# A change to a kernel

A Trainium2 kernel in raw Bass. Each change is traced through the code before it is run; then its result is given, and at the end why.

## The inputs

From the reference program:

~~~python
D_MODEL = 1024
BATCH = 1
SEQ = 256
DEPTH = 2
CHUNK = 64
N_META = 16
N_PAD = CHUNK - N_META
N_MIXERS = 2
RMS_EPS = 1e-6
L2_EPS = 1e-6
GDN_QK_HEADS = 8
GDN_V_HEADS = 16
GDN_HEAD_DIM = 128
GDN_CONV = 4
GDN_KEY_DIM = GDN_QK_HEADS * GDN_HEAD_DIM
GDN_VAL_DIM = GDN_V_HEADS * GDN_HEAD_DIM
GDN_QKV_DIM = 2 * GDN_KEY_DIM + GDN_VAL_DIM
GDN_IN = GDN_QKV_DIM + GDN_VAL_DIM + 2 * GDN_V_HEADS
ML_HEADS = 4
ML_QK_DIM = 128
ML_V_DIM = 256
ML_GATE_CAP = 15.0
ML_QK_TOT = ML_HEADS * ML_QK_DIM
ML_V_TOT = ML_HEADS * ML_V_DIM
ML_IN = 2 * ML_QK_TOT + 2 * ML_V_TOT + 2 * ML_HEADS
FFN_DIM = 2816
FFN_CONV = 3
N_GDN_LAYERS = (DEPTH + 1) // 2
N_ML_LAYERS = DEPTH // 2
CONV_WIDTH = 512
CONV_K = 3
SWA_HEADS = 8
SWA_KV_HEADS = 2
SWA_HEAD_DIM = 64
WINDOW = 128
SWA_BLOCK = 128
GLA_HEADS = 4
GLA_DK = 64
GLA_DV = 128
GLA_GATE_RANK = 16
GLA_GATE_TAU = 16.0
GLA_CHUNK = 64
MLA_HEADS = 4
MLA_Q_RANK = 256
MLA_KV_RANK = 128
MLA_NOPE = 64
MLA_ROPE = 32
MLA_V = 128
MLA_BLOCK = 128
def setup_inputs(seed=0):
    out = dict(first_inputs(seed))
    for name, value in second_inputs(seed + 1).items():
        if name != "x":
            out[name + "_2"] = value
    return out
def setup_inputs(seed=0):
    import zlib
    import numpy as np
    out = dict(_drawn_inputs(seed))
    spreads = {}
    factors = {'ev_sinks_2': 8.0,
     'od_gla_w_gate_2': 3.784,
     'od_gla_b_gate_2': 8.0,
     'od_gla_norm_g_2': 8.0,
     'od_mla_q_norm_g_2': 8.0,
     'od_mla_kv_norm_g_2': 8.0}
    for name, (base, spread) in spreads.items():
        noise = np.random.default_rng([zlib.crc32(name.encode()), seed]).standard_normal(out[name].shape)
        drawn = base * np.exp(spread * noise) if base else spread * noise
        out[name] = __import__('jax').numpy.asarray(drawn.astype(out[name].dtype))
    for name, factor in factors.items():
        out[name] = (out[name] * factor).astype(out[name].dtype)
    return out
~~~

## The kernel

This version passes the check below. Parts that the changes do not touch are left out, as marked.

~~~python
from contextlib import ExitStack
import numpy as np
import concourse.bass as bass
from concourse import mybir
from concourse.alu_op_type import AluOpType as ALU
F32 = mybir.dt.float32
F32R = mybir.dt.float32r
ACT = mybir.ActivationFunctionType
AX = mybir.AxisListType.X
P = 128
D = 1024
KC = D // P
N_META, SEQ = 16, 256
T1 = N_META + SEQ
T2 = SEQ
# ... lines 16 to 18 left out
GK, GV, GD = 8, 16, 128
CHUNKS = ((0, T1 % P), (T1 % P, P), (T1 % P + P, P))
NCH, HEAD_T = len(CHUNKS), T1 % P
LEVELS = [1 << s for s in range(1, HEAD_T.bit_length() - 1)]
NF = NCH - 1
GROWS = 48
# ... lines 25 to 30 left out
FF = 2816
FC = FF // P
# ... lines 33 to 35 left out
SLOTS = 4
AHEAD = 3
BLOCK = 8 * P
class Steps:
# ... lines 40 to 44 left out
    def mark(self, name):
        self.seen += 1
        base, turns = self.loop or (0, 1)
        self.table[name] = (base, self.seen, turns)
        return self.sem, 1
    def repeat(self, turns):
        return _Repeat(self, turns)
    def at(self, name, i=None):
        if not self.counted and name not in self.table:
            return self.sem, 1
        base, seen, turns = self.table[name]
        per_turn = self.table.get(("per turn", base), 0)
        if i is None:
            return self.sem, base + (turns - 1) * per_turn + seen
        return self.sem, i * per_turn + (base + seen)
# ... lines 60 to 64 left out
        self.base = s.seen
# ... lines 66 to 95 left out
          ("ev_in", "tiles", 18), ("ev_out", "wide", 8), ("up2", "tiles", 44), ("down2", "wide", 22),
          ("od_in", "tiles", 17), ("od_out", "wide", 8), ("up3", "tiles", 44), ("down3", "wide", 22)]
FIRST_BLOCK, _n = {}, 0
for _name, _kind, _count in PHASES:
    FIRST_BLOCK[_name] = _n
# ... lines 101 to 103 left out
def constants():
# ... lines 105 to 124 left out
    cols = np.arange(GROWS)[None]
# ... lines 126 to 142 left out
def lay_out(a):
# ... lines 144 to 148 left out
    def ffn(gate, up, down):
# ... lines 150 to 214 left out
    hs = np.concatenate([a["meta_tokens"], a["x"][0]], 0).T.reshape(KC, P, T1).transpose(1, 0, 2)
    return {name: np.ascontiguousarray(v) for name, v in dict(
        stream=stream, params=params, consts=constants(), mla=mla, hs=hs.reshape(P, -1)).items()}
SHAPES = dict(stream=(NBLOCKS, P, BLOCK), params=(P, NPARAM), consts=(P, NCONST), mla=(P, 2304),
              hs=(P, KC * T1))
def build(nc, stream, params, consts, mla, hs_in, out, table):
    ctx = ExitStack()
    def sb(name, shape):
        return ctx.enter_context(nc.sbuf_tensor(name, shape, F32))
    def sem(name):
        return ctx.enter_context(nc.semaphore(name))
    def shared(name, shape, other, other_shape):
        with nc.sbuf_tensor(name, shape, F32) as first:
            pass
        return first, ctx.enter_context(nc.sbuf_tensor(other, other_shape, F32R))
    raw = sb("raw", [P, SLOTS, BLOCK])
    whi = ctx.enter_context(nc.sbuf_tensor("whi", [P, SLOTS, BLOCK], F32R))
    wlo = ctx.enter_context(nc.sbuf_tensor("wlo", [P, SLOTS, BLOCK], F32R))
    par = sb("par", [P, NPARAM])
    con = sb("con", [P, NCONST])
    hs = sb("hs_sb", [P, KC, T1])
    xf, xs = shared("xf", [P, 2 * KC, T1], "xs", [P, 2 * KC, T1])
    y = sb("y", [P, KC, T1])
    sq = sb("sq", [P, KC, T1])
    rs, rsr = shared("rs", [P, 2, T1], "rsr", [P, 2, T1])
# ... lines 240 to 245 left out
    big, hf = shared("big", [P, 48, T1], "hf", [P, 48, T1])
    mix = sb("mix", [P, KC, T1])
    cv = sb("cv", [P, 8, T1])
    work = sb("work", [P, WORK])
    bank = [ctx.enter_context(nc.psum_tensor(f"bank{i}", [P, 512], F32)) for i in range(8)]
    def pv(name, k=0, n=1, rows=P):
        lo = AT[name][0] + k
        return par[0:rows, lo:lo + n]
# ... lines 254 to 256 left out
    ones, ident = cn("ones"), cn("ident")
# ... lines 258 to 260 left out
    block_loaded = [sem(f"block_loaded{s}") for s in range(SLOTS)]
# ... lines 262 to 264 left out
    bank_free = sem("bank_free")
# ... lines 266 to 268 left out
    def S(phase, engine):
        key = f"{phase}_{engine}"
        if key not in steps:
            steps[key] = Steps(sem(key), table, key)
        return steps[key]
    def sp_stream(sp):
        sp.dma_start(hs[:, :, :], hs_in.rearrange("p (c t) -> p c t", t=T1)).then_inc(hs_loaded, 16)
# ... lines 276 to 280 left out
        with sp.Fori(0, rounds - 1) as r:
            for s in range(SLOTS):
                sp.wait_ge(block_split, r * SLOTS + (s + 1))
                sp.dma_start(raw[:, s, :], stream[(r + 1) * SLOTS + s]).then_inc(block_loaded[s], 16)
        for n in range(rounds * SLOTS, NBLOCKS):
            sp.wait_ge(block_split, n - SLOTS + 1)
            sp.dma_start(raw[:, n % SLOTS, :], stream[n]).then_inc(block_loaded[n % SLOTS], 16)
    def split_hi(act, n, i=0):
        s = n % SLOTS
        act.wait_ge(block_loaded[s], i * (16 * 8 // SLOTS) + 16 * (n // SLOTS + 1))
        if n >= SLOTS:
            act.wait_ge(block_used, i * 8 + (n - SLOTS + 1))
        nc.scalar.activation(whi[:, s, :], raw[:, s, :], ACT.Copy).then_inc(hi_split, 1)
    def split_lo(dve, n, i=0):
        s = n % SLOTS
        dve.wait_ge(hi_split, i * 8 + (n + 1))
        nc.vector.tensor_tensor(wlo[:, s, :], raw[:, s, :], whi[:, s, :].bitcast(F32), ALU.subtract).then_inc(block_split, 1)
    def fourth(phase):
        return FIRST_BLOCK[phase] + AHEAD
    def split_all(engine, split, phase, lo=0, count=None):
        b0 = FIRST_BLOCK[phase] + AHEAD + lo
        n = min(count or COUNT[phase] - lo, NBLOCKS - b0)
        if n >= 16:
            with engine.Fori(0, n // 8) as i:
                for j in range(8):
                    split(engine, b0 + j, i)
        for j in range(n // 8 * 8 if n >= 16 else 0, n):
            split(engine, b0 + j)
    def three(out_, slot, c, hi, lo, start, stop):
        w = slice(c * P, (c + 1) * P)
        nc.tensor.matmul(out_, whi[:, slot, w], hi, start=start, stop=False)
        nc.tensor.matmul(out_, whi[:, slot, w], lo, start=False, stop=False)
# ... lines 313 to 319 stand in the diff
                w = slice(k * P, (k + 1) * P)
                pe.wait_ge(*S("norm", "act").at(f"{name}_hi{k}"))
                for j in range(AHEAD):
                    o, s = rhs_out(g0 + j, phase), (b0 + j) % SLOTS
# ... lines 324 to 337 stand in the diff
            g = g0 + j
# ... lines 339 to 345 stand in the diff
            with pe.Fori(0, turns) as i:
                for j in range(AHEAD, AHEAD + 8):
                    tile(j, i)
        for j in range(AHEAD + turns * 8, n):
            tile(j)
    def width(phase):
# ... lines 352 to 359 stand in the diff
        else:
            engine.wait_ge(block_used, used_after(phase))
# ... lines 362 to 368 stand in the diff
            lo = n + k if i is None else i * 8 + (n + k)
            pe.wait_ge(block_split, (0 if i is None else i * 8) + (b0 + k + 1))
            ready(pe, k, i)
            for m in range(8):
# ... lines 373 to 379 stand in the diff
        if n == 22:
            rows(0)
            with pe.Fori(0, 2) as i:
                for k in range(1, 9):
                    rows(k, i)
            for k in range(17, 22):
                rows(k)
        else:
            for k in range(n):
                rows(k)
    def pe_sum(pe, name, g, src, T):
        pe.wait_ge(bank_free, g + 1)
        for m in range(KC):
# ... lines 393 to 401 stand in the diff
        pe_sum(pe, name, g, lambda m: sq[:, m, :], T1)
    def pre_act(act, name, g, ready, meanwhile=lambda: None):
        for m in range(KC):
            ready(act, m)
            nc.scalar.activation(sq[:, m, :], hs[:, m, :], ACT.Square).then_inc(*S("norm", "act").mark(f"{name}_{m}"))
        meanwhile()
        act_scale(act, name, g, rs[:, 0, :], T1, D, eps_1)
        pre_act_hi(act, name)
    def pre_dve(dve, name, row):
        dve.wait_ge(*S("norm", "act").at(f"{name}_scale"))
        for m in range(KC):
            nc.vector.scalar_tensor_tensor(y[:, m, :], hs[:, m, :], pv("norm_w", row * KC + m), rs[:, 0, :],
                                           ALU.mult, ALU.mult).then_inc(*S("norm", "dve").mark(f"{name}_x{m}"))
        for m in range(KC):
            dve.wait_ge(*S("norm", "act").at(f"{name}_hi{m}"))
            nc.vector.tensor_tensor(xs[:, KC + m, :], y[:, m, :], xs[:, m, :].bitcast(F32), ALU.subtract
                                    ).then_inc(*S("norm", "dve").mark(f"{name}_lo{m}"))
    def pre_act_hi(act, name):
        for m in range(KC):
            act.wait_ge(*S("norm", "dve").at(f"{name}_x{m}"))
            nc.scalar.activation(xs[:, m, :], y[:, m, :], ACT.Copy).then_inc(*S("norm", "act").mark(f"{name}_hi{m}"))
    def mix_act(act, name, src, n, ready):
        ready(act)
        for k in range(n):
            nc.scalar.activation(hf[:, k, 0:src(k).shape[1]], src(k), ACT.Copy).then_inc(*S("norm", "act").mark(f"{name}_hi{k}"))
    def mix_dve(dve, name, src, n, ready):
        ready(dve)
        for k in range(n):
            T = src(k).shape[1]
            dve.wait_ge(*S("norm", "act").at(f"{name}_hi{k}"))
# ... lines 432 to 478 stand in the diff
        for m in range(AHEAD + 2, KC):
            scaled(m)
        dve.wait_ge(bank_free, 8 + g)
# ... lines 482 to 526 stand in the diff
            nc.vector.tensor_tensor(xs[:, KC + m, 0:T2], X(m), xs[:, m, 0:T2].bitcast(F32), ALU.subtract
                                    ).then_inc(*S("norm", "dve").mark(f"{name}_lo{m}"))
        for m in range(KC):
            add_y(dve, post, m)
            if m:
                lo(m - 1)
        lo(KC - 1)
        split_lo(dve, fourth("ev_in"))
    def last_act(act, post, name):
        for m in range(KC):
            act.wait_ge(*S("norm", "dve").at(f"{post}_h{m}"))
# ... lines 538 to 556 stand in the diff
                    ins.then_inc(*steps_.mark(f"{tag}_{tap}{a}"))
    CONV0, _c = {}, 0
    for name, n in (("gdn_in", 32), ("up0", 44), ("up1", 44), ("up2", 44), ("up3", 44)):
        CONV0[name] = _c
        _c += n
    def pairs(engine, pair, steps_=None):
        with ExitStack() as loop:
            i = loop.enter_context(engine.Fori(0, 5))
            if steps_:
                loop.enter_context(steps_.repeat(5))
# ... lines 567 to 570 left out
    def ffn_tiles(f, g0, j, i, base):
        t = 2 * j + base
        if f < 2:
            lo = AT[f"ffn{f}"][0]
            W = par[:, lo:lo + 176].rearrange("p (t k) -> p t k", k=4)
            w = [W[:, i * 8 + (t + a) if i is not None else t + a, :] for a in range(2)]
        else:
            w = [None] * 2
        return [(bank[(g0 + t + a) % 8], 2 * j + a, w[a]) for a in range(2)]
    TAIL = 4
    w_bias = head_v[:, 0:8]
    def ffn_act(act, f, g0):
        st, v, b0, c0 = S("ffn", "act"), S("ffn", "dve"), FIRST_BLOCK[f"up{f}"], CONV0[f"up{f}"]
        def pair(j, i, base):
            t, ii = base + 2 * j, 0 if i is None else i
            tiles = ffn_tiles(f, g0, j, i, base)
            split_hi(act, b0 + t + TAIL, ii)
            act.wait_ge(conv_taken, ii * 8 + (c0 + t + 2))
# ... lines 589 to 598 stand in the diff
                    wb = w_bias[:, 2 * j + a:2 * j + a + 1]
                    act.wait_ge(*v.at(f"u{f}_{base}_{j}{a}", i))
                    nc.scalar.activation(wb, tiles[a][0][:, T2:T2 + 1], ACT.Copy).then_inc(*st.mark(f"wb{f}_{base}_{j}{a}"))
                    if a == 0:
                        act.wait_ge(*st.at(f"wb{f}_{base}_{j}0", i))
                        nc.scalar.activation(cv[:, 2 * j, 0:T2], tiles[0][0][:, 0:T2], ACT.Silu, bias=wb).then_inc(*st.mark(f"silu{f}_{base}_{j}"))
                        split_hi(act, b0 + t + 1 + TAIL, ii)
        pairs(act, pair, st)
    def ffn_dve(dve, f, g0):
        st, a_, b0 = S("ffn", "dve"), S("ffn", "act"), FIRST_BLOCK[f"up{f}"]
        T = T1 if f < 2 else T2
        dve.wait_ge(*S("norm", "act").at(f"pre{2 * f + 1}_scale" if f < 2 else f"ln{2 * f - 4}v_scale"))
        def pair(j, i, base):
            t, ii = base + 2 * j, 0 if i is None else i
# ... lines 613 to 625 stand in the diff
                dve.wait_ge(*a_.at(f"wb{f}_{base}_{j}1", i))
                nc.vector.scalar_tensor_tensor(cv[:, 2 * j + 1, 0:T2], tiles[1][0][:, 0:T2], w_bias[:, 2 * j + 1:2 * j + 2], cv[:, 2 * j, 0:T2],
# ... lines 628 to 643 stand in the diff
            nc.gpsimd.tensor_copy(hi, h).then_inc(*st.mark(f"hi{f}_{base}_{j}"))
            pool.wait_ge(*st.at(f"hi{f}_{base}_{j}", i))
            nc.gpsimd.tensor_tensor(lo, h, hi.bitcast(F32), ALU.subtract).then_inc(conv_taken, 2)
        pairs(pool, pair, st)
    def ffn_ready(f):
        def ready(pe, k, i):
            c = 8 + CONV0[f"up{f}"] + 2 * (k + 1)
            pe.wait_ge(conv_taken, c if i is None else i * 16 + c)
        return ready
    G, _g = {}, 0
    for name, n in (("pre0", 1), ("gdn_g", 1), ("gdn_in", 32), ("gdn_out", 8), ("post0", 1), ("pre1", 1), ("up0", 44), ("down0", 8),
                    ("post1", 1), ("pre2", 1), ("ml_in", 13), ("ml_out", 8), ("post2", 1), ("pre3", 1), ("up1", 44),
                    ("down1", 8), ("post3", 1),
                    ("ev_in", 6), ("ev_out", 8), ("lm0", 1), ("lv0", 1), ("up2", 44), ("down2", 8), ("lm1", 1), ("lv1", 1),
                    ("od_in", 17), ("od_out", 8), ("lm2", 1), ("lv2", 1), ("up3", 44), ("down3", 8), ("lm3", 1), ("lv3", 1)):
        G[name] = _g
        _g += n
    def used_after(phase):
        return FIRST_BLOCK[phase] + COUNT[phase]
    at = lambda ap, c: ap[:, CHUNKS[c][0]:CHUNKS[c][0] + CHUNKS[c][1]]
# ... lines 664 to 668 left out
    FULL = slice(HEAD_T, T1)
# ... lines 670 to 689 left out
    c_tmp, st = early[:, 768:800], early[:, 800:804]
# ... lines 691 to 700 left out
    G_tok, bias, el, eG, gt = (tabs[:, NCH * GROWS + n * NCH * GV:NCH * GROWS + (n + 1) * NCH * GV] for n in range(5))
# ... lines 702 to 713 left out
        for n, (lo, m) in enumerate(cols):
# ... lines 715 to 720 left out
    def gdn_gates_act(act):
        g, a_ = G["gdn_g"], S("gdn", "act")
# ... lines 723 to 725 left out
        A(row_x, bank[g % 8][0:GROWS, 0:T1], ACT.Identity, bias=rows("gdn_dt"), scale=rows("gdn_sign")).then_inc(bank_free, 1)
        act.wait_ge(bank_free, 8 + g + 1)
        A(row_t, row_x, ACT.Abs).then_inc(*a_.mark("abs"))
        A(rows("gdn_a_log"), rows("gdn_a_log"), ACT.Exp).then_inc(*a_.mark("ea"))
        act.wait_ge(*a_.at("abs"))
        A(row_t, row_t, ACT.Exp, scale=-1.0).then_inc(*a_.mark("e"))
        act.wait_ge(*a_.at("e"))
        A(row_t, row_t, ACT.Ln, bias=1.0).then_inc(*a_.mark("softplus"))
# ... lines 734 to 736 left out
    def gdn_gates_dve(dve):
        v, a_ = S("gdn", "dve"), S("gdn", "act")
        dve.wait_ge(*a_.at("softplus"))
        nc.vector.scalar_tensor_tensor(row_t, row_x, 0.0, row_t, ALU.max, ALU.add).then_inc(*v.mark("sp"))
        dve.wait_ge(*v.at("sp"))
        nc.vector.tensor_scalar(row_t, row_t, pv("gdn_a_log", rows=GROWS), -1.0, ALU.mult, ALU.mult).then_inc(*v.mark("rows"))
    def gdn_squares_pool(pool):
        pl, c0 = S("gdn", "pool"), CONV0["gdn_in"]
        pool.wait_ge(*S("gates", "pe").at("gdn0"))
        for t in range(2 * GK):
            pool.wait_ge(conv_taken, 8 + c0 + t + 1)
            dst = (y, sq)[t // GK][:, t % GK, :]
            nc.gpsimd.tensor_tensor(dst, big[:, t, :], big[:, t, :], ALU.mult).then_inc(*pl.mark(f"sq{t}"))
    def gdn_in_tiles(j, i):
        lo = AT["gdn_conv"][0]
        W = par[:, lo:lo + 128].rearrange("p (t k) -> p t k", k=4)
        return [(bank[(G["gdn_in"] + 2 * j + a) % 8], 2 * j + a, W[:, i * 8 + (2 * j + a), :]) for a in range(2)]
    def gdn_in_dve(dve):
        st_, g0, b0 = S("gin", "dve"), G["gdn_in"], FIRST_BLOCK["gdn_in"]
        dve.wait_ge(bank_free, 8 + g0)
# ... lines 757 to 761 left out
    def gdn_in_act(act):
        st_, g0, b0, c0 = S("gin", "act"), G["gdn_in"], FIRST_BLOCK["gdn_in"], CONV0["gdn_in"]
        with act.Fori(0, 4) as i, st_.repeat(4):
            for j in range(4):
# ... lines 766 to 771 left out
                act.wait_ge(bank_free, i * 8 + (8 + g0 + 2 * j + 2))
                for a in range(2):
                    nc.scalar.activation(big[:, i * 8 + (2 * j + a), :], cv[:, 2 * j + a, :], ACT.Silu).then_inc(conv_taken, 1)
# ... lines 775 to 788 left out
    def gdn_pe(pe):
        m, v, a_, pl = S("gdn", "pe"), S("gdn", "dve"), S("gdn", "act"), S("gdn", "pool")
        mm, tr = nc.tensor.matmul, nc.tensor.transpose
        first = lambda c: slice(CHUNKS[c][0], CHUNKS[c][0] + P)
# ... lines 793 to 798 left out
        for k in range(GK):
            pe.wait_ge(*pl.at(f"sq{GK + k}"))
# ... lines 801 to 807 left out
        for c, (lo, n) in enumerate(CHUNKS):
# ... lines 809 to 849 left out
        for k in range(GK):
# ... lines 851 to 859 left out
            if k > 1:
                pe.wait_ge(*a_.at(f"D{k - 2}"))
# ... lines 862 to 876 left out
            if k == 1:
                pe.wait_ge(*v.at("st"))
                pe.wait_ge(*a_.at("ckk"))
                mm(bank[2][:, 256:258], cn("later"), st[:, 0:2], start=True, stop=True).then_inc(*m.mark("cH"))
# ... lines 881 to 926 left out
        last.then_inc(*m.mark("cv"))
# ... lines 928 to 1041 left out
        def squares(g, heads):
            for h in heads:
                pe.wait_ge(*a_.at(f"sq{h}"))
# ... lines 1045 to 1081 left out
    def gdn_act(act):
        m, v, a_, pl = S("gdn", "pe"), S("gdn", "dve"), S("gdn", "act"), S("gdn", "pool")
# ... lines 1084 to 1091 left out
        A(rk_row, bank[7][0:GROWS, 0:T1], ACT.Ln, bias=con_eps[0:GROWS, 0:1]).then_inc(*a_.mark("rk_ln"))
        act.wait_ge(*a_.at("rk_ln"))
        A(rk_row, rk_row, ACT.Exp, scale=-0.5).then_inc(*a_.mark("rk"))
# ... lines 1095 to 1100 left out
        A(eg_row, bank[1][0:GROWS, 0:T1], ACT.Exp).then_inc(*a_.mark("eg"))
        A(eG, bank[6][:, 144:192], ACT.Exp).then_inc(*a_.mark("eG"))
        A(gt, bank[6][:, 192:240], ACT.Exp).then_inc(*a_.mark("gt"))
# ... lines 1104 to 1106 left out
        A(el, el, ACT.Exp).then_inc(*a_.mark("el"))
# ... lines 1108 to 1258 left out
        m, v, a_, pl = S("gdn", "pe"), S("gdn", "dve"), S("gdn", "act"), S("gdn", "pool")
# ... lines 1260 to 1424 left out
        nc.vector.tensor_tensor(hf[:, 16 + k, :], big[:, 32 + k, :], hf[:, k, :].bitcast(F32), ALU.subtract).then_inc(*S("norm", "dve").mark(f"gdn_lo{k}"))
# ... lines 1426 to 1429 left out
        m, v, a_, pl = S("gdn", "pe"), S("gdn", "dve"), S("gdn", "act"), S("gdn", "pool")
# ... lines 1431 to 1485 left out
    VB = [(ML_D, ML_E)] + [(ML_A, ML_B)] * (MH - 1)
# ... lines 1487 to 1496 left out
        A(f_row, f_row, ACT.Identity, bias=pv("ml_fb", rows=MH)).then_inc(*s.mark("fb"))
        A(i_row, i_row, ACT.Identity, bias=pv("ml_ib", rows=MH)).then_inc(*s.mark("ib"))
        act.wait_ge(*s.at("fb"))
        A(f_row, f_row, ACT.Tanh, scale=1.0 / GATE_CAP).then_inc(*s.mark("tf"))
        act.wait_ge(*s.at("ib"))
        A(i_row, i_row, ACT.Tanh, scale=1.0 / GATE_CAP).then_inc(*s.mark("i"))
# ... lines 1503 to 1506 left out
        A(s_row, s_row, ACT.Exp, scale=-GATE_CAP).then_inc(*s.mark("ef"))
        act.wait_ge(*s.at("ef"))
        A(s_row, s_row, ACT.Ln, bias=1.0).then_inc(*s.mark("lf"))
        split(2)
    def scan(dve, s, tag, src, other, op, T, meanwhile=lambda n: None):
        step, n = 1, 0
        while step < T:
# ... lines 1514 to 1517 left out
            src, other = other, src
# ... lines 1519 to 1532 left out
        s, a_ = S("ml", "dve"), S("ml", "act")
# ... lines 1534 to 1561 left out
        a_ = S("ml", "act")
# ... lines 1563 to 1566 left out
        b0 = FIRST_BLOCK["ml_in"]
# ... lines 1568 to 1590 left out
        for b, (lo, n) in enumerate(JB):
# ... lines 1592 to 1594 left out
        m, v, a_ = S("ml", "pe"), S("ml", "dve"), S("ml", "act")
# ... lines 1596 to 1601 left out
        for b, (lo, n) in enumerate(JB):
# ... lines 1603 to 1605 left out
        m, v, a_ = S("ml", "pe"), S("ml", "dve"), S("ml", "act")
# ... lines 1607 to 1619 left out
        m, v, a_, pl = S("ml", "pe"), S("ml", "dve"), S("ml", "act"), S("ml", "pool")
# ... lines 1621 to 1632 left out
        m, a_ = S("ml", "pe"), S("ml", "act")
# ... lines 1634 to 1663 left out
    def ml_act(act):
        m, v, a_ = S("ml", "pe"), S("ml", "dve"), S("ml", "act")
# ... lines 1666 to 1675 left out
        def values(h):
            for d in range(2):
                act.wait_ge(*m.at(f"vt{h}{d}"))
                bk = VB[h][d]
# ... lines 1680 to 1691 left out
        def scale(h):
# ... lines 1693 to 1724 left out
        m, v, a_ = S("ml", "pe"), S("ml", "dve"), S("ml", "act")
# ... lines 1726 to 1806 left out
    def ln_src(name):
        def src(m):
# ... lines 1809 to 1816 left out
        name, g, a_ = f"ln{n}", G[f"lm{n}"], S("norm", "act")
# ... lines 1818 to 1830 left out
    def ln_dve(dve, n, which, layer, phase, wide, split):
        name, g = f"ln{n}", G[f"lm{n}"]
        st, a_ = S("norm", "dve"), S("norm", "act")
# ... lines 1834 to 1872 left out
    def residual_dve(dve, n, which, layer):
        st = S("norm", "dve")
# ... lines 1875 to 1884 left out
    def ev_in_act(act):
        g0, b0 = G["ev_in"], FIRST_BLOCK["ev_in"]
# ... lines 1887 to 1891 left out
    def od_in_act(act):
        g0, b0, a_, v = G["od_in"], FIRST_BLOCK["od_in"], S("od", "act"), S("od", "dve")
        for t, (fn, scale) in enumerate(OD_KINDS):
            bk, wb = bank[(g0 + t) % 8], w_bias[:, t % 8:t % 8 + 1]
# ... lines 1896 to 1900 left out
    def od_in_dve(dve):
        g0, b0, v = G["od_in"], FIRST_BLOCK["od_in"], S("od", "dve")
# ... lines 1903 to 1923 left out
        m, v, a_ = S(ph, "pe"), S(ph, "dve"), S(ph, "act")
        mm = nc.tensor.matmul
# ... lines 1926 to 1954 left out
    def attn_act(act, ph, U, sink, slot, meanwhile=lambda n: None):
        m, v, a_ = S(ph, "pe"), S(ph, "dve"), S(ph, "act")
# ... lines 1957 to 1976 left out
    def attn_dve(dve, ph, U, scale, mask, sink, meanwhile=lambda n: None):
        m, v, a_ = S(ph, "pe"), S(ph, "dve"), S(ph, "act")
# ... lines 1979 to 2092 left out
        v, m, a_ = S("swa", "dve"), S("swa", "pe"), S("swa", "act")
        A = nc.scalar.activation
        b0 = FIRST_BLOCK["ev_in"]
# ... lines 2096 to 2145 left out
    def even_dve(dve):
        v, m, a_, e = S("swa", "dve"), S("swa", "pe"), S("swa", "act"), S("ev", "dve")
        ts, stt, tt = nc.vector.tensor_scalar, nc.vector.scalar_tensor_tensor, nc.vector.tensor_tensor
        b0 = FIRST_BLOCK["ev_in"]
# ... lines 2150 to 2161 left out
        def taps(t):
# ... lines 2163 to 2166 left out
            for tap in (1, 2):
                dve.wait_ge(*v.at(f"z{t}_{tap - 1}"))
                stt(o[:, tap:], z[:, 0:T2 - tap], w[tap], o[:, tap:], ALU.mult, ALU.add).then_inc(*v.mark(f"z{t}_{tap}"))
        def masked(j):
# ... lines 2171 to 2178 left out
            for b in range(2):
                stt(pr[:, b * per:(b + 1) * per, :], bank[SCORE_BANKS[j][b]][:, :].rearrange("p (u w) -> p u w", u=per), 64 ** -0.5, mk,
                    ALU.mult, ALU.add).then_inc(*v.mark(f"s{j}_{b}"))
# ... lines 2182 to 2188 left out
        def weights(j):
# ... lines 2190 to 2196 left out
            tt(sm, sm, es, ALU.add).then_inc(*v.mark(f"sd{j}"))
# ... lines 2198 to 2201 left out
        def low(k):
            dve.wait_ge(*S("norm", "act").at(f"ev_hi{k}"))
            tt(hf[:, 8 + k, 0:T2], mix[:, k, 0:T2], hf[:, k, 0:T2].bitcast(F32), ALU.subtract).then_inc(*S("norm", "dve").mark(f"ev_lo{k}"))
# ... lines 2205 to 2244 left out
        mm = nc.tensor.matmul
# ... lines 2246 to 2265 left out
    def gla_keys_act(act, parts):
        A, v, a_ = nc.scalar.activation, S("gla", "dve"), S("gla", "act")
        for part in parts:
            if part == 0:
                act.wait_ge(*v.at("dq"))
                A(QG, QG, ACT.Exp).then_inc(*a_.mark("qg"))
            act.wait_ge(*v.at(f"k{part}"))
            if part < PH:
                A(KG[part], KG[part], ACT.Exp, scale=-1.0).then_inc(*a_.mark(f"k{part}"))
            else:
                A(KP[part - PH], KP[part - PH], ACT.Exp, scale=-1.0).then_inc(*a_.mark(f"k{part}a"))
                A(QP[part - PH], QP[part - PH], ACT.Exp).then_inc(*a_.mark(f"k{part}"))
# ... lines 2278 to 2300 left out
    def odd_pe(pe):
        m, v, a_ = S("gla", "pe"), S("gla", "dve"), S("gla", "act")
        mm = nc.tensor.matmul
# ... lines 2304 to 2307 left out
        pe.wait_ge(*S("mla", "act").at("sq"))
        for t in range(2):
            last = mm(bank[3][:, 0:T2], ones, csq[t], start=(t == 0), stop=(t == 1))
        last = mm(bank[4][:, 0:T2], ones, csq[2], start=True, stop=True)
# ... lines 2312 to 2324 left out
        for h in range(4):
            pe.wait_ge(*a_.at(f"sq{h}"))
            mm(bank[3 + h][:, 0:T2], ones, gs[h], start=True, stop=True).then_inc(*m.mark(f"ss{h}"))
    def odd_act(act):
        m, a_ = S("gla", "pe"), S("gla", "act")
# ... lines 2330 to 2333 left out
        last.then_inc(*S("mla", "act").mark("sq"))
        act.wait_ge(*m.at("gate"))
        for t in range(2):
            A(LA[:, t, :], bank[0][:, t * T2:(t + 1) * T2], ACT.Identity, bias=pv("gla_b", t)).then_inc(*a_.mark(f"x{t}"))
# ... lines 2338 to 2340 left out
        A(LB, LB, ACT.Exp, scale=-1.0).then_inc(*a_.mark("e"))
        act.wait_ge(*a_.at("e"))
        A(LB, LB, ACT.Ln, bias=1.0).then_inc(*a_.mark("ln"))
# ... lines 2344 to 2348 left out
        for h in range(4):
            act.wait_ge(*m.at(f"o{h}"))
            A(gs[h], bank[(0, 1, 2, 7)[h]][:, 0:T2], ACT.Square).then_inc(*a_.mark(f"sq{h}"))
        for h in range(4):
            act.wait_ge(*m.at(f"ss{h}"))
            A(gs[h], bank[3 + h][:, 0:T2], ACT.Ln, scale=1.0 / 128, bias=eps_1).then_inc(*a_.mark(f"l{h}"))
        for h in range(4):
            act.wait_ge(*a_.at(f"l{h}"))
            A(gs[h], gs[h], ACT.Exp, scale=-0.5).then_inc(*a_.mark(f"r{h}"))
    def odd_dve(dve):
        m, v, a_, pl = S("gla", "pe"), S("gla", "dve"), S("gla", "act"), S("gla", "pool")
# ... lines 2360 to 2364 left out
        stt(LA, LB, -1.0 / 16, LA, ALU.mult, ALU.add).then_inc(*v.mark("la"))
# ... lines 2366 to 2386 left out
        for h in range(4):
            dve.wait_ge(*v.at(f"y{h}"))
            stt(mix[:, h, 0:T2], go[h], pv("gla_norm"), big[:, 8 + h, 0:T2], ALU.mult, ALU.mult).then_inc(*v.mark(f"o{h}"))
    def odd_pool(pool):
        a_, pl = S("gla", "act"), S("gla", "pool")
# ... lines 2392 to 2413 left out
        m, v, a_ = S("mla", "pe"), S("mla", "dve"), S("mla", "act")
        mm = nc.tensor.matmul
# ... lines 2416 to 2438 left out
    def mla_norm_act(act):
        m, a_ = S("mla", "pe"), S("mla", "act")
        A = nc.scalar.activation
        act.wait_ge(*m.at("ss"))
        for n, name in enumerate(("q", "kv")):
            A(crs[n], bank[3 + n][:, 0:T2], ACT.Ln, scale=1.0 / (256, 128)[n], bias=eps_1).then_inc(*a_.mark(f"l{name}"))
        for n, name in enumerate(("q", "kv")):
            act.wait_ge(*a_.at(f"l{name}"))
            A(crs[n], crs[n], ACT.Exp, scale=-0.5).then_inc(*a_.mark(f"r{name}"))
    def mla_act(act):
        m, a_ = S("mla", "pe"), S("mla", "act")
# ... lines 2450 to 2457 left out
    def mla_norm_dve(dve):
        v, a_ = S("mla", "dve"), S("mla", "act")
        stt, tt = nc.vector.scalar_tensor_tensor, nc.vector.tensor_tensor
        dve.wait_ge(*a_.at("rkv"))
        for t in range(2):
            stt(cq[t], big[:, 12 + t, 0:T2], pv("mla_qn", t), crs[0], ALU.mult, ALU.mult).then_inc(*v.mark(f"cq{t}"))
        stt(ckv, big[:, 14, 0:T2], pv("mla_kvn"), crs[1], ALU.mult, ALU.mult).then_inc(*v.mark("ckv"))
# ... lines 2465 to 2468 left out
        for h in range(4):
            tt(krot[h][64:96], krr[64:96], tmp96[64:96], ALU.add).then_inc(*v.mark(f"kr{h + 2}"))
    def mla_dve(dve):
# ... lines 2472 to 2474 left out
        for h in range(4):
            bk = bank[(0, 5, 6, 7)[h]]
            dve.wait_ge(*m.at(f"q{h}"))
            tt(qrot[h], bk[0:96, 0:T2], cos, ALU.mult).then_inc(*v.mark(f"qa{h}"))
            dve.wait_ge(*v.at(f"q{h - 1}" if h else "kr5"))
            tt(tmp96, bk[0:96, T2:2 * T2], sin, ALU.mult).then_inc(*v.mark(f"qb{h}"))
            dve.wait_ge(*v.at(f"qb{h}"))
            tt(qrot[h], qrot[h], tmp96, ALU.add).then_inc(*v.mark(f"q{h}"))
# ... lines 2483 to 2490 left out
    eps_1 = con_eps[:, 0:1]
# ... lines 2492 to 2507 left out
    def _(pool):
        nc.gpsimd.memset(con_eps[:, 2:3], LN_EPS).then_inc(*S("init", "pool").mark("epsln"))
        nc.gpsimd.memset(con_eps[:, 0:1], RMS_EPS).then_inc(*S("init", "pool").mark("eps"))
# ... lines 2511 to 2585 left out
    def _(dve):
        nc.vector.memset(rs[:, 0, 0:1], 0.0).then_inc(bank_free, 8)
        nc.vector.memset(rs[:, 1, 0:1], 0.0).then_inc(conv_taken, 8)
# ... lines 2589 to 2609 left out
        split_all(dve, split_lo, "down1", 1, COUNT["down1"] - 2)
        post_dve(dve, "post3", G["post3"], 7, lambda: split_lo(dve, used_after("down1") + AHEAD - 1))
        last_dve(dve, "post3", "b2")
        split_all(dve, split_lo, "ev_in", 1, EV_FIRST)
# ... lines 2614 to 2624 left out
        ln_dve(dve, 2, "ln_mix", 1, 'up3', "od_out", lambda: split_lo(dve, used_after("od_out") + AHEAD - 1))
        ffn_dve(dve, 3, G["up3"])
        residual_dve(dve, 2, "ln_mix", 1)
        split_all(dve, split_lo, "down3", 1)
        ln_dve(dve, 3, "ln_ffn", 1, None, "down3", lambda: split_lo(dve, used_after("down3") + AHEAD - 1))
        residual_dve(dve, 3, "ln_ffn", 1)
    @block.tensor
    def _(pe):
        pe.wait_ge(loaded, 32)
        pre_pe(pe, "pre0", G["pre0"])
# ... lines 2635 to 2641 stand in the diff
        pe_tiles(pe, "up0", G["up0"], "pre1", None, in_wave("pre1"))
        pe_wide(pe, "down0", G["down0"], ffn_ready(0))
        post_pe(pe, "post1", G["post1"])
        pe_tiles(pe, "ml_in", G["ml_in"], "pre2", ML_FIRST, in_wave("pre2"))
        ml_pe(pe)
        pe_wide(pe, "ml_out", G["ml_out"], mix_ready("ml"), ml_banks_read)
        post_pe(pe, "post2", G["post2"])
        pe_tiles(pe, "up1", G["up1"], "pre3", None, in_wave("pre3"))
        pe_wide(pe, "down1", G["down1"], ffn_ready(1))
        post_pe(pe, "post3", G["post3"])
        pe_tiles(pe, "ev_in", G["ev_in"], "b2", EV_FIRST)
# ... lines 2653 to 2682 left out
~~~

## The check

Each version is built for the chip and then run in the instruction-level simulator with its race detector on. The run must end, and the outputs must be finite and agree with the reference within bounds. A version can fail by a data race, a semaphore race, a deadlock, NaN or inf, wrong values, a read of memory that it has not written, or a refusal by the build. The simulator fills memory that was never written with NaN and refuses most reads of bytes that still belong to an earlier tile.

## Change 1, to the kernel above

~~~diff
--- before.py
+++ after.py
@@ -313,7 +313,7 @@
         return nc.tensor.matmul(out_, wlo[:, slot, w], hi, start=False, stop=stop)
     def pe_tiles(pe, phase, g0, name, count=None, meanwhile=lambda k: None):
         b0, n = FIRST_BLOCK[phase], count or COUNT[phase]
-        T = width(phase)
+        T = cols(phase)
         mm = nc.tensor.matmul
         for k in range(KC + 1):
             if k < KC:
@@ -324,14 +324,14 @@
                     if k == 0:
                         pe.wait_ge(block_split, b0 + j + 1)
                         pe.wait_ge(bank_free, g0 + j + 1)
-                    mm(o, whi[:, s, w], xs[:, k, 0:T], start=(k == 0), stop=False)
-                    mm(o, wlo[:, s, w], xs[:, k, 0:T], start=False, stop=False)
+                    mm(o, whi[:, s, w], xs[:, k, T], start=(k == 0), stop=False)
+                    mm(o, wlo[:, s, w], xs[:, k, T], start=False, stop=False)
             if k:
                 meanwhile(k - 1)
                 w = slice((k - 1) * P, k * P)
                 pe.wait_ge(*S("norm", "dve").at(f"{name}_lo{k - 1}"))
                 for j in range(AHEAD):
-                    last = mm(rhs_out(g0 + j, phase), whi[:, (b0 + j) % SLOTS, w], xs[:, KC + k - 1, 0:T], start=False, stop=(k == KC))
+                    last = mm(rhs_out(g0 + j, phase), whi[:, (b0 + j) % SLOTS, w], xs[:, KC + k - 1, T], start=False, stop=(k == KC))
                     if k == KC:
                         last.then_inc(block_used, 1)
         def tile(j, i=0):
@@ -339,7 +339,7 @@
             pe.wait_ge(block_split, i * 8 + (b0 + j + 1))
             pe.wait_ge(bank_free, i * 8 + (g + 1))
             for k in range(KC):
-                last = three(rhs_out(g, phase), (b0 + j) % SLOTS, k, xs[:, k, 0:T], xs[:, KC + k, 0:T], k == 0, k == KC - 1)
+                last = three(rhs_out(g, phase), (b0 + j) % SLOTS, k, xs[:, k, T], xs[:, KC + k, T], k == 0, k == KC - 1)
             last.then_inc(block_used, 1)
         turns = (n - AHEAD) // 8
         if turns:
@@ -352,8 +352,16 @@
         if FIRST_BLOCK[phase] < FIRST_BLOCK["ev_in"]:
             return T1
         return TB if phase in ("up2", "od_in", "up3") else T2
+    CONV_HALO = 2
+    FIRST_TOKEN = {"ml_out": N_META - CONV_HALO, "up1": N_META - CONV_HALO, "down1": N_META}
+    POST_FIRST = {"post0": 0, "post1": 0, "post2": FIRST_TOKEN["ml_out"], "post3": FIRST_TOKEN["down1"]}
+    PRE_FIRST = {"pre1": 0, "pre2": 0, "pre3": FIRST_TOKEN["up1"]}
+    FFN_FIRST = (0, FIRST_TOKEN["up1"], 0, 0)
+    FFN_OUT = (0, FIRST_TOKEN["down1"], 0, 0)
+    def cols(phase):
+        return slice(FIRST_TOKEN.get(phase, 0), width(phase))
     def rhs_out(g, phase):
-        return bank[g % 8][:, 0:width(phase)]
+        return bank[g % 8][:, cols(phase)]
     def wide_done(engine, phase, m):
         if m < 7:
             engine.wait_ge(*S("wide", "pe").at(f"{phase}_m{m}"))
@@ -362,7 +370,7 @@
     ML_HALF = 24
     def pe_wide(pe, phase, g0, ready, bank_ready=lambda pe, b: None):
         b0, n = FIRST_BLOCK[phase], COUNT[phase]
-        T = T1 if b0 < FIRST_BLOCK["ev_in"] else T2
+        T = cols(phase)
         up = ML_HALF if phase == "ml_out" else 0
         def rows(k, i=None):
             at = k if i is None else i * 8 + k
@@ -373,7 +381,7 @@
                 if k == 0 and i is None:
                     pe.wait_ge(bank_free, g0 + m + 1)
                     bank_ready(pe, (g0 + m) % 8)
-                last = three(rhs_out(g0 + m, phase), (b0 + k) % SLOTS, m, hf[:, up + at, 0:T], hf[:, up + lo, 0:T], k == 0, k == n - 1)
+                last = three(rhs_out(g0 + m, phase), (b0 + k) % SLOTS, m, hf[:, up + at, T], hf[:, up + lo, T], k == 0, k == n - 1)
                 if i is None and k == n - 1 and m < 7:
                     last.then_inc(*S("wide", "pe").mark(f"{phase}_m{m}"))
             last.then_inc(block_used, 1)
@@ -393,9 +401,9 @@
             pe.wait_ge(*S("norm", "act").at(f"{name}_{m}"))
             last = nc.tensor.matmul(bank[g % 8][:, 0:T], ones, src(m), start=(m == 0), stop=(m == KC - 1))
         last.then_inc(*S("norm", "pe").mark(name))
-    def act_scale(act, name, g, dst, T, count, eps):
+    def act_scale(act, name, g, dst, T, count, eps, lo=0):
         act.wait_ge(*S("norm", "pe").at(name))
-        nc.scalar.activation(dst, bank[g % 8][:, 0:T], ACT.Ln, bias=eps, scale=1.0 / count).then_inc(bank_free, 1)
+        nc.scalar.activation(dst, bank[g % 8][:, lo:T], ACT.Ln, bias=eps, scale=1.0 / count).then_inc(bank_free, 1)
         act.wait_ge(bank_free, 8 + g + 1)
         nc.scalar.activation(dst, dst, ACT.Exp, scale=-0.5).then_inc(*S("norm", "act").mark(f"{name}_scale"))
     def pre_pe(pe, name, g):
@@ -432,47 +440,49 @@
             nc.vector.tensor_tensor(hf[:, n + k, 0:T], src(k), hf[:, k, 0:T].bitcast(F32), ALU.subtract
                                     ).then_inc(*S("norm", "dve").mark(f"{name}_lo{k}"))
     FIRST_SUM = 3
-    def keep_clock(pe, g, n, lo=0):
+    def keep_clock(pe, g, n, lo=0, t=0):
         pe.wait_ge(bank_free, g + 1)
         for _ in range(n):
-            nc.tensor.matmul(bank[g % 8][:, 0:T2], hf[:, lo, 0:P], hf[:, lo + 1, 0:T2], start=True, stop=True)
-    def sums_pe(pe, name, src, g, parts, T):
+            nc.tensor.matmul(bank[g % 8][:, 0:T2], hf[:, lo, t:t + P], hf[:, lo + 1, t:t + T2], start=True, stop=True)
+    def sums_pe(pe, name, src, g, parts, T, lo=0):
         for m, first, last_one in parts:
             if first:
                 pe.wait_ge(bank_free, g + 1)
             who, mark, ap = src(m)
             pe.wait_ge(*S("norm", who).at(mark))
-            last = nc.tensor.matmul(bank[g % 8][:, 0:T], ones, ap, start=first, stop=last_one)
+            last = nc.tensor.matmul(bank[g % 8][:, lo:T], ones, ap, start=first, stop=last_one)
         if last_one:
             last.then_inc(*S("norm", "pe").mark(name))
     def post_src(name):
+        lo = POST_FIRST[name]
         def src(m):
-            return ("dve", f"{name}_sum{FIRST_SUM - 1}", sq[:, 0, :]) if m == 0 else ("act", f"{name}_{m}", sq[:, m, :])
+            return ("dve", f"{name}_sum{FIRST_SUM - 1}", sq[:, 0, lo:T1]) if m == 0 else ("act", f"{name}_{m}", sq[:, m, lo:T1])
         return src
     def post_pe(pe, name, g):
         sums_pe(pe, name, post_src(name), g, ((3, True, False), (4, False, False), (0, False, False), (5, False, False),
-                                              (6, False, False), (7, False, True)), T1)
-        keep_clock(pe, g + 1, 16, ML_HALF if name == "post2" else 0)
+                                              (6, False, False), (7, False, True)), T1, POST_FIRST[name])
+        keep_clock(pe, g + 1, 16, ML_HALF if name == "post2" else 0, N_META)
     def post_act(act, name, g, phase):
+        lo = POST_FIRST[name]
         for m in range(KC):
             wide_done(act, phase, m)
-            nc.scalar.activation(sq[:, m, :], bank[(g - 8 + m) % 8][:, 0:T1], ACT.Square).then_inc(*S("norm", "act").mark(f"{name}_{m}"))
+            nc.scalar.activation(sq[:, m, lo:T1], bank[(g - 8 + m) % 8][:, lo:T1], ACT.Square).then_inc(*S("norm", "act").mark(f"{name}_{m}"))
         split_hi(act, used_after(phase) + AHEAD - 1)
         act.wait_ge(*S("norm", "pe").at(name))
-        nc.scalar.activation(rs[:, 1, :], bank[g % 8][:, 0:T1], ACT.Ln, bias=eps_1, scale=1.0 / D).then_inc(*S("norm", "act").mark(f"{name}_ln"))
+        nc.scalar.activation(rs[:, 1, lo:T1], bank[g % 8][:, lo:T1], ACT.Ln, bias=eps_1, scale=1.0 / D).then_inc(*S("norm", "act").mark(f"{name}_ln"))
         act.wait_ge(*S("norm", "act").at(f"{name}_ln"))
-        nc.scalar.activation(rs[:, 1, :], rs[:, 1, :], ACT.Exp, scale=-0.5).then_inc(*S("norm", "act").mark(f"{name}_scale"))
+        nc.scalar.activation(rs[:, 1, lo:T1], rs[:, 1, lo:T1], ACT.Exp, scale=-0.5).then_inc(*S("norm", "act").mark(f"{name}_scale"))
     def post_dve(dve, name, g, row, split):
-        v = S("norm", "dve")
+        v, lo = S("norm", "dve"), POST_FIRST[name]
         def scaled(m):
             dve.wait_ge(*S("norm", "act").at(f"{name}_{m}"))
-            nc.vector.tensor_scalar(y[:, m, :], bank[(g - 8 + m) % 8][:, 0:T1], pv("norm_w", row * KC + m), None, ALU.mult).then_inc(bank_free, 1)
+            nc.vector.tensor_scalar(y[:, m, lo:T1], bank[(g - 8 + m) % 8][:, lo:T1], pv("norm_w", row * KC + m), None, ALU.mult).then_inc(bank_free, 1)
         scaled(0)
         for m in range(1, FIRST_SUM):
             dve.wait_ge(*S("norm", "act").at(f"{name}_{m}"))
             if m > 1:
                 dve.wait_ge(*v.at(f"{name}_sum{m - 1}"))
-            nc.vector.tensor_tensor(sq[:, 0, :], sq[:, 0, :], sq[:, m, :], ALU.add).then_inc(*v.mark(f"{name}_sum{m}"))
+            nc.vector.tensor_tensor(sq[:, 0, lo:T1], sq[:, 0, lo:T1], sq[:, m, lo:T1], ALU.add).then_inc(*v.mark(f"{name}_sum{m}"))
         for m in range(1, AHEAD + 2):
             scaled(m)
         split()
@@ -482,45 +492,47 @@
         dve.wait_ge(*S("norm", "act").at(f"{name}_scale"))
         nc.vector.memset(w_bias[:, 0:1], 0.0).then_inc(bank_free, 1)
     def add_y(dve, name, m):
-        v = S("norm", "dve")
-        nc.vector.tensor_tensor(y[:, m, :], y[:, m, :], rs[:, 1, :], ALU.mult).then_inc(*v.mark(f"{name}_y{m}"))
+        v, t = S("norm", "dve"), slice(POST_FIRST[name], T1)
+        nc.vector.tensor_tensor(y[:, m, t], y[:, m, t], rs[:, 1, t], ALU.mult).then_inc(*v.mark(f"{name}_y{m}"))
         dve.wait_ge(*v.at(f"{name}_y{m}"))
-        nc.vector.tensor_tensor(hs[:, m, :], hs[:, m, :], y[:, m, :], ALU.add).then_inc(*v.mark(f"{name}_h{m}"))
-    def pair_sum(dve, name, m, T):
+        nc.vector.tensor_tensor(hs[:, m, t], hs[:, m, t], y[:, m, t], ALU.add).then_inc(*v.mark(f"{name}_h{m}"))
+    def pair_sum(dve, name, m, T, lo=0):
         v = S("norm", "dve")
         dve.wait_ge(*S("norm", "act").at(f"{name}_{m}"))
-        nc.vector.tensor_tensor(sq[:, m, 0:T], sq[:, m - 1, 0:T], sq[:, m, 0:T], ALU.add).then_inc(*v.mark(f"{name}_pair{m}"))
-    def pairs_in_wave(pe, name, g, T):
+        nc.vector.tensor_tensor(sq[:, m, lo:T], sq[:, m - 1, lo:T], sq[:, m, lo:T], ALU.add).then_inc(*v.mark(f"{name}_pair{m}"))
+    def pairs_in_wave(pe, name, g, T, lo=0):
         def src(m):
-            return "dve", f"{name}_pair{m}", sq[:, m, 0:T]
+            return "dve", f"{name}_pair{m}", sq[:, m, lo:T]
         def meanwhile(k):
             if k % 2 == 0 and k:
-                sums_pe(pe, name, src, g, ((k - 1, k == 2, False),), T)
+                sums_pe(pe, name, src, g, ((k - 1, k == 2, False),), T, lo)
             if k == KC - 1:
-                sums_pe(pe, name, src, g, ((KC - 1, False, True),), T)
+                sums_pe(pe, name, src, g, ((KC - 1, False, True),), T, lo)
         return meanwhile
     def next_dve(dve, post, name, row, phase):
+        t = slice(PRE_FIRST[name], T1)
         def lo(m):
             dve.wait_ge(*S("norm", "act").at(f"{name}_hi{m}"))
-            nc.vector.scalar_tensor_tensor(xs[:, KC + m, :], hs[:, m, :], pv("norm_w", row * KC + m), xs[:, m, :].bitcast(F32),
+            nc.vector.scalar_tensor_tensor(xs[:, KC + m, t], hs[:, m, t], pv("norm_w", row * KC + m), xs[:, m, t].bitcast(F32),
                                            ALU.mult, ALU.subtract).then_inc(*S("norm", "dve").mark(f"{name}_lo{m}"))
         for m in range(KC):
             add_y(dve, post, m)
             if m:
                 lo(m - 1)
             if m % 2 == 0 and m:
-                pair_sum(dve, name, m - 1, T1)
+                pair_sum(dve, name, m - 1, T1, t.start)
         lo(KC - 1)
-        pair_sum(dve, name, KC - 1, T1)
+        pair_sum(dve, name, KC - 1, T1, t.start)
         split_lo(dve, fourth(phase))
     def next_act(act, post, name, row, g, phase):
+        t = slice(PRE_FIRST[name], T1)
         for m in range(KC):
             act.wait_ge(*S("norm", "dve").at(f"{post}_h{m}"))
-            nc.scalar.activation(xs[:, m, :], hs[:, m, :], ACT.Copy, scale=pv("norm_w", row * KC + m)).then_inc(*S("norm", "act").mark(f"{name}_hi{m}"))
-            nc.scalar.activation(sq[:, m, :], hs[:, m, :], ACT.Square).then_inc(*S("norm", "act").mark(f"{name}_{m}"))
+            nc.scalar.activation(xs[:, m, t], hs[:, m, t], ACT.Copy, scale=pv("norm_w", row * KC + m)).then_inc(*S("norm", "act").mark(f"{name}_hi{m}"))
+            nc.scalar.activation(sq[:, m, t], hs[:, m, t], ACT.Square).then_inc(*S("norm", "act").mark(f"{name}_{m}"))
             if m == 4:
                 split_hi(act, fourth(phase))
-        act_scale(act, name, g, rs[:, 0, :], T1, D, eps_1)
+        act_scale(act, name, g, rs[:, 0, t], T1, D, eps_1, t.start)
     def last_dve(dve, post, name):
         def lo(m):
             dve.wait_ge(*S("norm", "act").at(f"{name}_hi{m}"))
@@ -538,19 +550,19 @@
             nc.scalar.activation(xs[:, m, 0:T2], X(m), ACT.Copy).then_inc(*S("norm", "act").mark(f"{name}_hi{m}"))
             if m == 4:
                 split_hi(act, fourth("ev_in"))
-    def conv_first(steps_, tag, tiles, taps, a):
+    def conv_first(steps_, tag, tiles, taps, a, lo=0):
         bk, slot, w = tiles[a]
         args = dict(scale=w[:, taps - 1:taps])
         if taps == 3:
             args["bias"] = w[:, taps:taps + 1]
-        nc.scalar.activation(cv[:, slot, :], bk[:, 0:T1], ACT.Identity, **args).then_inc(*steps_.mark(f"{tag}{a}"))
-    def conv_rest(dve, steps_, first, tag, tiles, i, taps):
+        nc.scalar.activation(cv[:, slot, lo:T1], bk[:, lo:T1], ACT.Identity, **args).then_inc(*steps_.mark(f"{tag}{a}"))
+    def conv_rest(dve, steps_, first, tag, tiles, i, taps, lo=0):
         for tap in range(1, taps):
             for a, (bk, slot, w) in enumerate(tiles):
                 o = cv[:, slot, :]
                 dve.wait_ge(*(first.at(f"{tag}{a}", i) if tap == 1 else steps_.at(f"{tag}_{tap - 1}{a}", i)))
-                ins = nc.vector.scalar_tensor_tensor(o[:, tap:T1], bk[:, 0:T1 - tap], w[:, taps - 1 - tap:taps - tap],
-                                                     o[:, tap:T1], ALU.mult, ALU.add)
+                ins = nc.vector.scalar_tensor_tensor(o[:, lo + tap:T1], bk[:, lo:T1 - tap], w[:, taps - 1 - tap:taps - tap],
+                                                     o[:, lo + tap:T1], ALU.mult, ALU.add)
                 if tap == taps - 1 and a == 1:
                     ins.then_inc(bank_free, 2)
                 else:
@@ -589,10 +601,10 @@
             if f < 2:
                 for a in range(2):
                     act.wait_ge(*v.at(f"u{f}_{base}_{j}{a}", i))
-                    conv_first(st, f"f{f}_{base}_{j}", tiles, 3, a)
+                    conv_first(st, f"f{f}_{base}_{j}", tiles, 3, a, FFN_FIRST[f])
                 split_hi(act, b0 + t + 1 + TAIL, ii)
                 act.wait_ge(bank_free, ii * 8 + (8 + g0 + t + 2))
-                o = cv[:, 2 * j, :]
+                o = cv[:, 2 * j, FFN_OUT[f]:T1]
                 nc.scalar.activation(o, o, ACT.Silu).then_inc(*st.mark(f"silu{f}_{base}_{j}"))
             else:
                 for a in range(2):
@@ -613,13 +625,13 @@
             tiles = ffn_tiles(f, g0, j, i, base)
             def scaled(a):
                 dve.wait_ge(block_used, ii * 8 + (b0 + t + a + 1))
-                u = tiles[a][0][:, 0:T]
-                nc.vector.tensor_tensor(u, u, rs[:, 0, 0:T], ALU.mult).then_inc(*st.mark(f"u{f}_{base}_{j}{a}"))
+                u = tiles[a][0][:, FFN_FIRST[f]:T]
+                nc.vector.tensor_tensor(u, u, rs[:, 0, FFN_FIRST[f]:T], ALU.mult).then_inc(*st.mark(f"u{f}_{base}_{j}{a}"))
             scaled(0)
             split_lo(dve, b0 + t + TAIL, ii)
             scaled(1)
             if f < 2:
-                conv_rest(dve, st, a_, f"f{f}_{base}_{j}", tiles, i, 3)
+                conv_rest(dve, st, a_, f"f{f}_{base}_{j}", tiles, i, 3, FFN_FIRST[f])
                 split_lo(dve, b0 + t + 1 + TAIL, ii)
             else:
                 split_lo(dve, b0 + t + 1 + TAIL, ii)
@@ -628,16 +640,16 @@
                                                ALU.add, ALU.mult).then_inc(bank_free, 2)
         pairs(dve, pair, st)
     def ffn_pool(pool, f, g0):
-        st, T = S("ffn", "pool"), T1 if f < 2 else T2
+        st, t = S("ffn", "pool"), slice(FFN_OUT[f], T1 if f < 2 else T2)
         def pair(j, i, base):
             ii = 0 if i is None else i
             k = base // 2 + j
-            h = cv[:, 2 * j + 1, 0:T]
-            hi = hf[:, k if i is None else i * 4 + k, 0:T]
-            lo = hf[:, FC + k if i is None else i * 4 + (FC + k), 0:T]
+            h = cv[:, 2 * j + 1, t]
+            hi = hf[:, k if i is None else i * 4 + k, t]
+            lo = hf[:, FC + k if i is None else i * 4 + (FC + k), t]
             if f < 2:
                 pool.wait_ge(*S("ffn", "act").at(f"silu{f}_{base}_{j}", i))
-                nc.gpsimd.tensor_tensor(h, cv[:, 2 * j, 0:T], h, ALU.mult).then_inc(*st.mark(f"h{f}_{base}_{j}"))
+                nc.gpsimd.tensor_tensor(h, cv[:, 2 * j, t], h, ALU.mult).then_inc(*st.mark(f"h{f}_{base}_{j}"))
                 pool.wait_ge(*st.at(f"h{f}_{base}_{j}", i))
             else:
                 pool.wait_ge(bank_free, ii * 8 + (8 + g0 + base + 2 * j + 2))
@@ -2635,7 +2647,7 @@
         gates_pe(pe, "gdn", G["gdn_g"], ((0, GROWS),), "gdn_gates", GROWS, T1, xk, lambda k: S("norm", "dve").at(f"pre0_x{k}"))
         pe_tiles(pe, "gdn_in", G["gdn_in"], "pre0", 32)
         gdn_pe(pe)
-        in_wave = lambda name: pairs_in_wave(pe, name, G[name], T1)
+        in_wave = lambda name: pairs_in_wave(pe, name, G[name], T1, PRE_FIRST[name])
         ln_wave = lambda n: pairs_in_wave(pe, f"ln{n}v", G[f"lv{n}"], T2)
         pe_wide(pe, "gdn_out", G["gdn_out"], mix_ready("gdn"), gdn_banks_read)
         post_pe(pe, "post0", G["post0"])
~~~

### Trace

1. The hunks in order.
 - `pe_tiles`: `T` becomes a slice `cols(phase)`; the `xs` operands and `rhs_out` are sliced by it.
 - New tables: `CONV_HALO`, `FIRST_TOKEN`, `POST_FIRST`, `PRE_FIRST`, `FFN_FIRST`, `FFN_OUT`, `cols`. `rhs_out` uses `cols`.
 - `pe_wide`: the `hf` operands are sliced by `cols`.
 - `act_scale`: new `lo`, for the bank read.
 - `keep_clock`: new column offset `t`. `sums_pe`, `post_src`, `post_pe`, `post_act`, `post_dve`, `add_y`: columns from `lo` on `sq`, `y`, `rs[:, 1]`, `hs` and the banks.
 - `pair_sum`, `pairs_in_wave`, `next_dve`, `next_act`: columns from `PRE_FIRST`.
 - `conv_first`, `conv_rest`, `ffn_act`, `ffn_dve`, `ffn_pool`: columns from `FFN_FIRST` or `FFN_OUT`.
 - `in_wave` passes `PRE_FIRST[name]`.
 No semaphore line is added or removed.

2. The numbers. T1 = 16 + 256 = 272. `FIRST_TOKEN` gives 14 for ml_out and up1, 16 for down1, 0 for the rest. So post2 = 14, post3 = 16, pre3 = 14, `FFN_FIRST` = (0, 14, 0, 0) and `FFN_OUT` = (0, 16, 0, 0). Phases before ml_out therefore keep their columns, apart from `keep_clock`.

3. Does `pe_wide` change width for late phases, since `T` was T1 or T2 and `width` may return TB? TB is given only for `"up2", "od_in", "up3"`, none of them wide. ev_out, down2, od_out and down3 get 0:T2, as before. For `pe_tiles`, `cols` starts at 0 everywhere but up1. Output and moving operand now share one slice, so their widths agree: 258 for ml_out and up1, 256 for down1.

4. Operand legality. Column 14 starts at byte 56 and column 16 at byte 64, both multiples of 4. The output ends at column 272 of 512, inside one 2 KiB bank, as the Trainium skill's PSUM page requires. Counts 258 and 256 are even, and the innermost step stays 1. Nothing printed points to a refusal.

5. ml_out, first trip: k = 0, m = 0 writes `bank[(g0)%8][:, 14:272]` with start, from `hf[:, 24, 14:272]` and `hf[:, 32, 14:272]`. The old version read 0:272 of the same rows behind the same `ready`, so the new read is a subset already covered by that wait. The start clears the bank's bits only, so columns 0:14 keep old data. Does anyone read them? `post_act` reads `[:, lo:T1]` and `scaled` reads `[:, lo:T1]`, both with lo = 14. No reader of 0:14 is printed.

6. post2 on the engines. ACT writes `sq[:, m, 14:272]` for m = 0 to 7. DVE accumulates `sq[:, 0, lo:T1]` for m = 1, 2. PE takes m = 3, 4, 0, 5, 6, 7 through `post_src`, each AP `lo:T1`, into `bank[g % 8][:, lo:T]`; start falls on 3 and stop on 7. Row 0 already holds 0+1+2. `post_act` then reads `bank[g % 8][:, lo:T1]` and writes `rs[:, 1, lo:T1]`, waiting on `{name}_ln` before Exp. `add_y` multiplies `y[:, m, t]` by `rs[:, 1, t]` with t = 14:272, waits on `_y{m}`, then adds to `hs`. Every slice matches.

7. `keep_clock` is new for every post: `hf[:, lo, t:t + P]` is 16:144 and `hf[:, lo + 1, t:t + T2]` is 16:272, so it ends at the row's end. Are 256:272 written, having not been read here before? For post0 and post1, rows 0 and 1 were read over 0:272 by the preceding `pe_wide`, which waited for them. For post2, rows 24 and 25 were read over 14:272. For post3, rows 0 and 1 were written by `ffn_pool` over 16:272 and read by down1 over 16:272. In that last case an offset of 0 would have reached columns 0:16 that this FFN no longer writes; t = 16 avoids them.

8. Could a later writer of `hf` overtake these reads? The next `hf` writer for post2 is the pool in up1, which waits on `silu`. That follows conv steps, which follow `scaled`, which waits on `block_used` from `pe_tiles`. Those increments sit on matmuls after `keep_clock` on PE, and the TensorE page says matmuls start and complete in program order. The added columns are covered by the same increment. The bank `g + 1` it writes at 0:256 belongs to pre3, whose first pair sum uses start=True on PE afterwards.

9. pre3. ACT writes `xs[:, m, 14:272]` and `sq[:, m, 14:272]` after `post2_h{m}`, which wrote `hs` over the same columns. DVE's `lo(m)` writes `xs[:, KC + m, 14:272]` after `_hi{m}`. `pair_sum` runs for m = 1, 3, 5, 7 over `lo:T` with lo = `t.start` = 14. PE's wave sums k - 1 = 1, 3, 5 at k = 2, 4, 6, then 7, into `bank[:, 14:272]`. `act_scale` reads `lo:T` into a dst of `rs[:, 0, 14:272]`: 258 on each side. For pre1 and pre2 start is 0, so nothing moves. Other callers leave `lo` at 0.

10. up1. Tile j = 0 writes bank columns 14:272. `scaled` multiplies `[:, 14:272]` by `rs[:, 0, 14:272]`. `conv_first` writes `cv[:, slot, 14:272]`. Tap 1: output 15:272 from bank 14:271, 257 each. Tap 2: output 16:272 from bank 14:270, 256 each. Is any needed tap lost? Token 16 receives 16, 15 and 14, complete. Tokens 14 and 15 stay partial, but Silu uses `FFN_OUT[f]:T1` = 16:272 and the pool's `t` is 16:272. A middle pair in the Fori and the last pair use the same slices; only indices move.

11. The pool writes `hf` hi rows k and lo rows 22 + k over 16:272. down1 reads `hf[:, at, 16:272]` and writes banks at 16:272. post3 then uses lo = 16 throughout, and `add_y` updates `hs[:, m, 16:272]`.

12. Does anything after post3 need tokens 0:16? `last_act` copies `X(m)` into `xs[:, m, 0:T2]`, so X has 256 columns, which fits 16:272 of `hs`. X's definition is left out. Earlier layers mix across tokens, but ml's sequence mixing runs on ml_in, whose columns are unchanged. The halo of 2 equals FFN_CONV - 1.

13. Names. `cols` inside `gates_pe` is evidently its own argument. `constants` has a separate local. In `next_dve` the inner function `lo` does not collide, because the slice is `t`; in `post_dve` `lo` is an integer. `at` in `rows` is local. `PRE_FIRST` holds pre1 to pre3, the names printed as passed to `in_wave`. A later rebinding of `cols` in left-out lines cannot be seen.

14. Semaphores: every then_inc and wait keeps its count; only APs change. No step produced a fault. The riskiest access is the convolution's left edge at up1, closed by `o[:, lo + tap:T1]` with `FFN_OUT` = 16, and next `keep_clock` reaching 272, closed by the widths written to `hf`. What stays open is the unseen X and any unseen reader of meta columns. The forecast is a pass.

Verdict before the run: it passes the check (chance of passing: 91 in 100).

### Result

The version passed the check. It also gave the right result on a Trainium2 chip.

## Why change 1 passed

A near version read memory that it had not written, or went out of bounds:

~~~text
RuntimeError: Attempt to read data for sbuf tensor hf (id: 25) accessed memory that's potentially conflicting with
  - big (line 227, 
~~~

From that version to this one:

~~~diff
--- before.py
+++ after.py
@@ -441,8 +441,8 @@
                                     ).then_inc(*S("norm", "dve").mark(f"{name}_lo{k}"))
     FIRST_SUM = 3
-    def keep_clock(pe, g, n, lo=0):
+    def keep_clock(pe, g, n, lo=0, t=0):
         pe.wait_ge(bank_free, g + 1)
         for _ in range(n):
-            nc.tensor.matmul(bank[g % 8][:, 0:T2], hf[:, lo, 0:P], hf[:, lo + 1, 0:T2], start=True, stop=True)
+            nc.tensor.matmul(bank[g % 8][:, 0:T2], hf[:, lo, t:t + P], hf[:, lo + 1, t:t + T2], start=True, stop=True)
     def sums_pe(pe, name, src, g, parts, T, lo=0):
         for m, first, last_one in parts:
@@ -462,5 +462,5 @@
         sums_pe(pe, name, post_src(name), g, ((3, True, False), (4, False, False), (0, False, False), (5, False, False),
                                               (6, False, False), (7, False, True)), T1, POST_FIRST[name])
-        keep_clock(pe, g + 1, 16, ML_HALF if name == "post2" else 0)
+        keep_clock(pe, g + 1, 16, ML_HALF if name == "post2" else 0, N_META)
     def post_act(act, name, g, phase):
         lo = POST_FIRST[name]
~~~

The change stops layer-one FFN code from writing the first columns of `hf`. `ffn_pool` now writes `hf` only over `t = slice(FFN_OUT[f], ...)`, which is 16:272 for f = 1. `keep_clock` reads `hf` rows 0 and 1 at post3 merely to keep the array busy. With `t=N_META` it reads 16:144 and 16:272, all written by that pool pass. Down1's matmuls, earlier on the same queue, waited for those rows.

The near version read `hf[:, lo, 0:P]` and `hf[:, lo + 1, 0:T2]`, so it reached columns 0:16. `shared("big", ..., "hf", ...)` puts both tensors on the same bytes, and the message says the `hf` read conflicts with `big`. The message names no instruction, but the site follows by elimination. The kernel before the change passed with the same `keep_clock` reads, the repair alters only the call in `post_pe`, and the code that writes the rows read at post0, post1 and post2 still writes the same columns, so only post3 is left. Before this change the pool wrote 0:272, which covered an offset of 0.

The deciding rule is the checker's, shown by the message: most reads, a plain matmul's among them, may not touch bytes that still belong to another tensor. The near version on a chip is not run. Its product would be overwritten, because the next group into that bank after post3, the first tile of ev_in, begins with `start=(k == 0)` over the same columns 0:256, so harm there is doubtful.

The trace in hindsight. Step 7 decided it: it named columns 0:16 at post3 as unwritten by the shortened `ffn_pool` and said "t = 16 avoids them"; the near run bears this out. The recounted widths hold: 258, 257 and 256, with ends at 272. Step 8 follows only post2's next `hf` writer; the next writers of these bytes after post1 and post3 are not traced there. Step 12 leaned on the left-out definition of `X`, and step 13 on the left-out `gates_pe` argument. The pass settles for the simulator, and the chip result for the values, that no output needed the dropped meta columns. Step 14 ranked the convolution edge above `keep_clock`, though the near version failed at the latter.

To carry over. When a change narrows the columns a producer writes into a buffer that shares bytes with another tensor, check every reader of that buffer, including dummy matmuls whose result is discarded, against the new written range.
